# A change to a kernel

A Trainium2 kernel in Tile for eight cores. Each change is traced through the code before it is run; then its result is given, and at the end why.

## The inputs

From the reference program:

~~~python
D_MODEL = 1024
BATCH = 1
SEQ = 2048
DEPTH = 1
CTX_LEN = 256
GRID_W = 64
MIX_W = 2 * D_MODEL
SSD_W = MIX_W // 2
HY_W = MIX_W - SSD_W
SSD_HEADDIM = 64
SSD_HEADS = SSD_W // SSD_HEADDIM
SSD_GROUPS = 2
SSD_STATE = 128
SSD_CONV = 3
CHUNK = 128
HY_CONV = 3
HY_EMB = 33
HY_BANDS = (HY_EMB - 1) // 2
HY_FILT_W = 64
HY_TARGET = 1e-2
HY_FAST_PCT = 0.3
HY_SLOW_PCT = 1.5
HY_MIN_DECAY = math.log(HY_TARGET) / HY_SLOW_PCT
HY_MAX_DECAY = math.log(HY_TARGET) / HY_FAST_PCT
EPS = 1e-6
XBC_W = SSD_W + 2 * SSD_GROUPS * SSD_STATE
COL_ZS = 0
COL_XBC = COL_ZS + SSD_W
COL_DT = COL_XBC + XBC_W
COL_ZH = COL_DT + 2 * SSD_HEADS
COL_HY = COL_ZH + HY_W
IN_W = COL_HY + 3 * HY_W
kernel_name = 'hymba_ssd_hyena_prefix_dit'
~~~

The reference program's inputs, by name, type and shape, before any split over the cores:

~~~text
x: bfloat16 [1, 2048, 1024]
c: bfloat16 [1, 1024]
ctx: bfloat16 [1, 256, 1024]
c_ctx: bfloat16 [1024]
norm_w: bfloat16 [1, 1024]
ada_w: bfloat16 [1, 1024, 3072]
ada_b: bfloat16 [1, 3072]
w_in: bfloat16 [1, 1024, 6688]
ssd_conv_w: bfloat16 [1, 3, 1536]
ssd_conv_b: bfloat16 [1, 1536]
dt_bias: bfloat16 [1, 2, 16]
a_log: bfloat16 [1, 2, 16]
d_skip: bfloat16 [1, 2, 16]
hy_conv_w: bfloat16 [1, 3, 3072]
hy_conv_b: bfloat16 [1, 3072]
filt_w1: bfloat16 [1, 33, 64]
filt_b1: bfloat16 [1, 64]
filt_w2: bfloat16 [1, 64, 64]
filt_b2: bfloat16 [1, 64]
filt_w3: bfloat16 [1, 64, 64]
filt_b3: bfloat16 [1, 64]
filt_w4: bfloat16 [1, 64, 2048]
filt_freq: bfloat16 [1, 64]
hy_bias: bfloat16 [1, 1024]
gnorm_w: bfloat16 [1, 2048]
w_out: bfloat16 [1, 2048, 1024]
final_norm_w: bfloat16 [1024]
~~~

## The kernel

This version passes the check below. Parts that the changes do not touch are left out, as marked.

~~~python
import math
import numpy as np
import concourse.bass as bass
from concourse import mybir
import concourse.tile as tile
from concourse.libnrt import CoreAddress, logical_to_physical_core_id, get_dma_mask_from_physical
BF = mybir.dt.bfloat16
F32 = mybir.dt.float32
AF = mybir.ActivationFunctionType
OP = mybir.AluOpType
ALL = [list(range(8))]
EPS = 1e-6
W8 = ("core_a", "core_b", "hbm")
C_ZS, C_XBC, C_DT, C_ZH, C_HY = 0, 1024, 2560, 2592, 3616
def input_shard_spec():
    return {
        "x": (None, W8, None),
        "ctx": (None, W8, None),
        "ada_w": (None, None, W8),
        "ada_b": (None, W8),
        "dt_bias": (None, None, W8),
        "a_log": (None, None, W8),
        "d_skip": (None, None, W8),
        "hy_bias": (None, W8),
    }
def fft_consts():
# ... lines 27 to 32 left out
    for b in range(32):
        q[:, b, 0] = np.cos(2 * np.pi * n1 * b / 64)
        q[:, b, 1] = -np.sin(2 * np.pi * n1 * b / 64) if b else np.cos(np.pi * n1)
    for m in range(4):
        F1[m, :, :, :, m] = q
# ... lines 38 to 49 left out
    R = np.zeros((128, 64))
    I = np.zeros((128, 64))
# ... lines 52 to 58 left out
    sp[:, 1, 0], sp[:, 1, 64] = 0, 0
    w = np.full(32, 2.0)
    w[0] = 1.0
    Mi[0:32, 0, 0:64] = w[:, None] * np.cos(th0).T
    Mi[64:96, 0, 0:64] = -w[:, None] * np.sin(th0).T
    Mi[64, 0, 0:64] = np.cos(np.pi * n2)
    Mi[32:64, 0, 64:128] = 2 * np.cos(th3).T
    Mi[96:128, 0, 64:128] = -2 * np.sin(th3).T
    G1 = np.zeros((2, 32, 32))
    for b in range(32):
        G1[0, b] = (2 if b else 1) * np.cos(2 * np.pi * n1 * b / 64) / 4096
        G1[1, b] = (-2 * np.sin(2 * np.pi * n1 * b / 64) if b else np.cos(np.pi * n1)) / 4096
    G = np.zeros((2, 64, 2, 32))
    for m in range(2):
        G[m, :, m, :] = G1.reshape(64, 32)
    return (F1.reshape(128, 256), Mu.reshape(128, -1), Mi.reshape(128, -1),
            sp.reshape(128, -1), G.reshape(128, 64))
def perm_positions():
    j, m, n1 = np.meshgrid(np.arange(16), np.arange(4), np.arange(32), indexing="ij")
    return (64 * n1 + 4 * j + m).reshape(-1)
def kernel(tc, ins, outs):
    nc = tc.nc
    out = outs[0]
    V, A, P, T = nc.vector, nc.scalar, nc.gpsimd, nc.tensor
    pid = nc.partition_id()
    bf = np.dtype("float32")
    import ml_dtypes
    bfn = ml_dtypes.bfloat16
    F1, Mu, Mi, sp, G = fft_consts()
    L = 2048
    pos = perm_positions()
# ... lines 90 to 92 left out
    ph = (f * wv).astype(np.float64)
    feats = np.concatenate([t[:, None], np.cos(ph), -np.sin(ph)], axis=1).astype(np.float32)
    feats_p = np.ascontiguousarray(feats[pos].T)
    negt = np.ascontiguousarray(-t[pos].reshape(16, 128).T)
    deltas = np.abs(np.linspace(math.log(1e-2) / 1.5, math.log(1e-2) / 0.3, 1024, dtype=np.float32))
    k = np.arange(128)
# ... lines 99 to 101 left out
    lt = (k[:, None] < k[None, :]).astype(np.float32)
    masks = np.concatenate([le, ge, gt, lt, np.eye(128, dtype=np.float32)], axis=1)
    sgn = np.ones((128, 1), np.float32)
    sgn[:64] = -1.0
    d_F1 = nc.inline_tensor(F1.astype(bfn), name="cF1")
    Mu3 = Mu.reshape(128, 32, 128)
    Mu3 = np.concatenate([Mu3, -Mu3[:, :, 0:64]], axis=2).reshape(128, -1)
    d_Mu = nc.inline_tensor(Mu3.astype(bfn), name="cMu")
    d_Mi = nc.inline_tensor(Mi.astype(bfn), name="cMi")
    d_sp = nc.inline_tensor(sp.astype(bfn), name="csp")
    d_G = nc.inline_tensor(G.astype(bfn), name="cG")
    d_feat = nc.inline_tensor(feats_p, name="cfeat")
    d_negt = nc.inline_tensor(np.concatenate([negt, sgn], axis=1), name="cnegt")
    d_delta = nc.inline_tensor(deltas.reshape(1, 1024), name="cdelta")
    d_mask = nc.inline_tensor(masks.astype(bfn), name="cmask")
    from contextlib import ExitStack
    with ExitStack() as es:
        cp = es.enter_context(tc.sbuf_pool(name="cp", bufs=1))
        xp = es.enter_context(tc.sbuf_pool(name="xp", bufs=1))
        wk = es.enter_context(tc.sbuf_pool(name="wk", bufs=2))
        pp = es.enter_context(tc.psum_pool(name="pp", bufs=1))
        share = dict(win="A", x0="A", yo1="A", sdf="BC", zz="hpv", stt="BC", of0="hpv", of1="BC", yg1="xdt", x1="D", ys="D", o1_0="D",
                     yh="E", o1_1="E", cl="E", cvb="H", y2_1="A", xn="F", u="F", yg0="F", h3g="G", xcg="G", XTu="G", y2_0="G", xs="I", yo0="I",
                     w_bc="xdt", bc_in="hpv", w_dta="xsc", dl="BCc", cnn="junk", xdc="junk", cn="BC", ada_w="hpv", gb="src0", fnw="src1", craw="feat", gath0="H", gath1="cM")
        def sb(shape, dt, name):
            return cp.tile(shape, dt, name=name, tag=share.get(name, name))
        def wt(shape, dt, tag, bufs=2):
            return wk.tile(shape, dt, name=tag, tag=tag, bufs=bufs)
        def ps(tag, shape=(128, 512), dt=F32, bufs=None):
            if tag == "yT":
                return pp.tile(list(shape), dt, name="yT", tag="yT", bufs=2)
            return pp.tile(list(shape), dt, name=tag, tag="ps", bufs=6)
        SY, AC, PO = nc.sync, nc.scalar, nc.gpsimd
        class gated:
            def __init__(self, on):
                self.on = on
            def __enter__(self):
                state["gate"] = self.on
            def __exit__(self, *a):
                state["gate"] = None
        state = {"gate": None}
        sync_dma = SY.dma_start
        def ld(**kw):
            i = sync_dma(**kw)
            if state["gate"] is not None:
                a, b = (getattr(q, "ins", q) for q in (i, state["gate"]))
                tc.add_manual_dep(a, b.name, mybir.DependencyInfo(mybir.DependencyClass.Sync, mybir.DependencyReason.SCHED_ONLY), reason="gate")
            return i
        ada_w = sb([128, 8, 384], BF, "ada_w")
        xl = sb([128, 2, 1024], BF, "xl")
        cl = sb([32, 1024], BF, "cl")
        cvec = sb([128, 2, 8], BF, "cvec")
        adab = sb([128, 3], BF, "adab")
# ... lines 155 to 165 left out
        SY.dma_start(out=ada_w[:], in_=ins["ada_w"][0].rearrange("(k p) c -> p k c", p=128))
        PO.dma_start(out=cl[:], in_=ins["ctx"][0])
        AC.dma_start(out=adab[:], in_=ins["ada_b"][0].rearrange("(i p) -> p i", p=128))
        SY.dma_start(out=xl[:], in_=ins["x"][0].rearrange("(t p) d -> p t d", p=128))
# ... lines 170 to 198 left out
        def ldw(name, col, eng):
            w = cp.tile([128, 8, 128], BF, name=name, tag="w", bufs=4)
            ld(out=w[:], in_=w_in[:, :, bass.ds(pid * 128 + col, 128)])
            return w
        w_dt = sb([128, 8, 2, 2], BF, "w_dt")
        w_dta = sb([128, 8, 32], BF, "w_dta")
        def f32(src, shape, name):
            o = sb(shape, F32, name)
            V.tensor_copy(o[:], src[:])
            return o
        neghalf = sb([128, 2], F32, "neghalf")
        V.memset(neghalf[:], -0.5)
        def rsqrt_mean(dst, ssum, n, np_=128):
            w = ssum.shape[-1]
            V.tensor_scalar(dst, ssum, 1.0 / n, EPS, OP.mult, OP.add)
            P.tensor_tensor(dst, dst, neghalf[0:np_, 0:w], OP.pow)
        svec = sb([128, 8, 2], BF, "svec")
# ... lines 216 to 222 left out
        rc = sb([32, 1], F32, "rc")
        xn = sb([128, 2, 1024], BF, "xn")
        src0 = sb([128, 8, 160], BF, "src0")
        src1 = sb([128, 8, 128], BF, "src1")
        xg0 = xp.tile([128, 8, 8, 160], BF, name="xg0", offset=0)
        xg1 = xp.tile([128, 8, 8, 128], BF, name="xg1", offset=20480)
        sc1 = sb([64, 1], F32, "sc1")
        sc2 = sb([64, 3], F32, "sc2")
        MAGIC = 1.5 * 2.0 ** 23
        h3 = sb([64, 256], BF, "h3")
        h3g = sb([64, 8, 256], BF, "h3g")
        win = sb([128, 16, 128], BF, "win")
        ENG = mybir.EngineType
        with tc.manual_schedule(engines={ENG.DVE, ENG.Activation}):
            A.activation(svec[:].rearrange("p k i -> p i k"), cvec[:], AF.Silu)
            adps = ps("mm")
            for i in range(3):
                for kk in range(8):
                    T.matmul(adps[:, 2 * i:2 * i + 2], ada_w[:, kk, 128 * i:128 * i + 128], svec[:, kk, :], start=kk == 0, stop=kk == 7)
            ad_i = V.tensor_tensor(ad[:], adps[:, 0:6].rearrange("p (i j) -> p i j", i=3), adab[:].unsqueeze(2).broadcast_to([128, 3, 2]), OP.add)
            with tc.collective(replica_groups=ALL, shared_outs=[adg[:]], sems=1) as cc:
                inc = cc.remote_dma_broadcast_einops(adg[:], ad[:].rearrange("p i j -> p (i j)"), remote_sem=cc.sems[0], repeat="R p f -> S p R f")
                cc.wait_inc(cc.sems[0], inc, acquire=[adg[:]])
            adv = adg[:].rearrange("p r (i j) -> p (r i) j", i=3)
            with gated(ad_i):
                ld(out=w_bc[:], in_=w_in[:, :, C_XBC + 1024:C_XBC + 1536])
                for i in range(4):
# ... lines 250 to 257 left out
                ld(out=w_dta[:], in_=w_in[:, :, C_DT:C_DT + 32])
            A.activation(junk[0:32, :], cl[:], AF.Square, accum_out=ssc[:])
            A.activation(junk[:], xl[:, 0, :], AF.Square, accum_out=ss[:, 0:1])
            junk2 = sb([128, 1024], BF, "cn")
            V.scalar_tensor_tensor(junk2[:], xl[:, 1, :], 1.0, xl[:, 1, :], OP.mult, OP.mult, accum_out=ss[:, 1:2])
            rsqrt_mean(rc[:], ssc[:], 1024, 32)
            rsqrt_mean(rx[:], ss[:], 1024)
            fw1f = f32(fw1, [33, 64], "fw1f")
            fbf = f32(fb, [64, 4], "fbf")
# ... lines 267 to 270 left out
            def layer(l):
                zp = ps("mm", (64, 256))
                T.matmul(zp[:], fw1f[:] if l == 0 else fw23f[:, l - 1, :], state["cur"][:], start=True, stop=True)
                yv = wt([64, 256], F32, "t1")
                rv = wt([64, 256], F32, "t2")
                V.tensor_scalar(yv[:], zp[:], sc1[:], sc2[:, l:l + 1], OP.mult, OP.add)
                V.tensor_scalar(rv[:], yv[:], MAGIC, MAGIC, OP.add, OP.subtract)
                V.tensor_tensor(yv[:], yv[:], rv[:], OP.subtract)
                hn = h3 if l == 2 else wt([64, 256], F32, "E")
                A.activation(hn[:], yv[:], AF.Sin, scale=6.283185)
                state["cur"] = hn
# ... lines 282 to 296 left out
            def modulate(dst, src, kk, eng):
                if eng is V:
                    return V.tensor_scalar(dst, src, asc[:, kk, 0:1], adv[:, kk, 0:1], OP.mult, OP.add)
                return A.activation(dst, src, AF.Identity, scale=asc[:, kk, 0:1], bias=adv[:, kk, 0:1])
# ... lines 301 to 313 left out
        with tc.collective(replica_groups=ALL, shared_outs=[xg0[:], xg1[:], h3g[:]], sems=3) as cc:
            inc = cc.remote_dma_broadcast_einops(xg0[:].rearrange("p r k t -> p r (k t)"), src0[:].rearrange("p k t -> p (k t)"), remote_sem=cc.sems[0], repeat="R p f -> S p R f")
            inc1 = cc.remote_dma_broadcast_einops(xg1[:].rearrange("p r k t -> p r (k t)"), src1[:].rearrange("p k t -> p (k t)"), remote_sem=cc.sems[1], repeat="R p f -> S p R f")
            inc2 = cc.remote_dma_broadcast_einops(h3g[:], h3[:], remote_sem=cc.sems[2], repeat="R p f -> S p R f")
            cc.wait_inc(cc.sems[0], inc, acquire=[xg0[:]])
            cc.wait_inc(cc.sems[1], inc1, acquire=[xg1[:]])
            cc.wait_inc(cc.sems[2], inc2, acquire=[h3g[:]])
        with gated(last_src):
            ld(out=skp[:], in_=ins["hy_bias"][0:1, :])
# ... lines 323 to 336 left out
        xcg = sb([128, 8, 256], BF, "xcg")
        ones = sb([128, 128], BF, "ones")
# ... lines 339 to 341 left out
        with tc.issue_after(last_src.ins):
# ... lines 343 to 349 left out
            for q in range(4):
                for t3 in range(3):
                    V.tensor_scalar(dgc[:, q, t3, :], ident, scwf[:, t3:t3 + 1] if q == 0 else hcwf[:, q - 1, t3:t3 + 1], None, OP.mult)
        def flat(ap):
            return ap.rearrange("p a b -> p (a b)")
        hold = {}
        def g_bc():
            cvs = []
            cvb = sb([128, 4, 4, 64], F32, "cvb")
            def fin(i):
                A.activation(bc_in[:, 4 * (i % 2), 256 * (i // 2):256 * (i // 2) + 256], flat(cvs[i]), AF.Silu)
            for i in range(4):
                g, isc = i % 2, i // 2
                o = ps("mm", (128, 288))
# ... lines 364 to 379 left out
            od = ps("mm", (128, 2, 32))
# ... lines 381 to 393 left out
            with tc.collective(replica_groups=ALL, shared_outs=[bc32[:]], sems=1, stream="b") as cc:
                inc = cc.remote_dma_broadcast_einops(bc32[:], bc_in32[:], remote_sem=cc.sems[0], rearrange="R p S f -> S p R f")
                cc.wait_inc(cc.sems[0], inc, acquire=[bc32[:]])
            yield
        def Bc(ch):
            return bc[:, ch // 2, 128 * (ch % 2):128 * (ch % 2) + 128]
        def Cc(ch):
            return bc[:, ch // 2, 256 + 128 * (ch % 2):384 + 128 * (ch % 2)]
        HH = sb([128, 2, 32, 128], BF, "H")
# ... lines 403 to 407 left out
                o = ps("mm", (128, 2, 256))
# ... lines 409 to 425 left out
        def g_filt():
            sdf = sb([128, 2, 16, 128], BF, "sdf")
            sf, df = sdf[:, 0], sdf[:, 1]
            for j2 in range(8):
                hp = ps("mm", (128, 2, 2, 128))
                for jj in range(2):
                    T.matmul(flat(hp[:, jj]), h3v[:, 2 * j2 + jj, :], flat(fw4sd[:]), start=True, stop=True)
                V.tensor_tensor(sdf[:, :, 2 * j2:2 * j2 + 2, :].rearrange("p u j c -> p j u c"), hp[:],
                                win[:, 2 * j2:2 * j2 + 2, :].unsqueeze(2).broadcast_to([128, 2, 2, 128]), OP.mult)
                if j2 == 0:
                    h0 = ps("mm", (1, 128))
                    T.matmul(h0[:], h3v[:, 0, 0:1], fw4[:, 0, :], start=True, stop=True)
                    V.tensor_tensor(sf[0:1, 0, :], h0[:], skp[:], OP.add)
                    V.tensor_copy(df[0:1, 0, :], h0[:])
                if j2 % 2:
                    yield
            for XT, H, which in ((sf, Hr, 0), (df, Hi, 1)):
                res = []
                yield from g_fwd(XT, res)
                A2 = res[0]
                for b4 in range(8):
                    o = ps("mm", (128, 4, 128))
                    for bb in range(4):
                        b = 4 * b4 + bb
                        if b == 0:
                            T.matmul(o[:, bb, :], csp[:, which, :], A2[:, b, :], start=True, stop=True)
                            continue
                        T.matmul(o[0:64, bb, :], cMu[:, b, 64 * which:64 * which + 64], A2[:, b, :], start=True, stop=True)
                    if b4 == 0:
                        A.activation(H[:, 0, :], o[:, 0, :], AF.Copy, scale=1.0 - 2 * which)
                    lo = 0 if b4 else 1
                    if b4 % 2 == 0:
                        V.tensor_scalar(H[0:64, 4 * b4 + lo:4 * b4 + 4, :], o[0:64, lo:4], 1.0 - 2 * which, None, OP.mult)
                    else:
                        A.activation(H[0:64, 4 * b4:4 * b4 + 4, :], o[0:64], AF.Copy, scale=1.0 - 2 * which)
                    if b4 % 4 == 3:
                        lo = 1 if b4 == 3 else 16
                        SY.dma_start(out=H[64:128, lo:4 * b4 + 4, :], in_=H[0:64, lo:4 * b4 + 4, :])
                    if b4 % 2:
                        yield
        def proj(w, c, rh):
            o = ps("mm", (128, 512))
            for kk in range(8):
                if c == 0:
                    rhs = xg0[:, 4 * rh:4 * rh + 4, kk, 32:160]
                else:
                    rhs = xg1[:, 4 * rh:4 * rh + 4, kk, :]
                T.matmul(o[:], w[:, kk, :], rhs, start=kk == 0, stop=kk == 7)
            return o
        def tview(tl, c, rh):
            return tl[:, 1024 * c + 512 * rh:1024 * c + 512 * rh + 512]
        def g_conv(w, q, fin):
            pend = None
            def conv(c, rh, yb):
                o2 = ps("mm", (128, 8, 64))
                T.matmul(o2[:], dgc[:, q, 1, :], yb[:], start=True, stop=False, skip_group_check=True)
                T.matmul(o2[:, :, 1:64], dgc[:, q, 0, :], yb[:, :, 0:63], start=False, stop=False, skip_group_check=True)
                T.matmul(o2[:, :, 0:63], dgc[:, q, 2, :], yb[:, :, 1:64], start=False, stop=True, skip_group_check=True)
                fin(c, rh, flat(o2[:]))
# ... lines 485 to 495 left out
        def g_gate(w, dst):
            for c in range(2):
                for rh in range(2):
                    o = proj(w, c, rh)
                    A.activation(tview(dst, c, rh), o[:], AF.Silu)
                    yield
        def tok(tl, ch):
            off = 1024 * (ch % 2) + 128 * (ch // 2)
            return tl[:, off:off + 128]
        xs = sb([128, 2048], BF, "xs")
# ... lines 506 to 517 left out
        gwf = sb([128, 2], F32, "gwf")
        dsum = sb([128, 1], F32, "dsum")
        def g_dt():
            P.tensor_copy(xcg[:].rearrange("p k (r t) -> p k r t", r=8), xg0[:, :, :, 0:32].rearrange("p r k t -> p k r t"))
            with tc.issue_after(hold["last_bc"].ins):
                V.tensor_copy(gwf[:], gw[:])
                V.tensor_tensor(dsum[:], dsk[:, 0:1], dsk[:, 1:2], OP.add)
            yield from g_conv(w_xs, 0, lambda c, rh, o: A.activation(tview(xs, c, rh), o, AF.Silu, bias=scbf[:]))
            dtp = ps("mm", (128, 2, 4))
            for m in range(2):
                for kk in range(8):
                    T.matmul(dtp[:, m, :], xcg[:, kk, 128 * m:128 * m + 128], w_dt[:, kk].rearrange("p d h -> p (d h)"), start=kk == 0, stop=kk == 7)
            bias = dtb[:].rearrange("p d h -> p (d h)")
            V.tensor_tensor(dt[:, 16:18], dtp[:], bias.unsqueeze(1).broadcast_to([128, 2, 4]), OP.add)
            V.tensor_tensor(dt[:, 0:16].rearrange("p (r t) e -> p r t e", t=2), bc32[:, :, 292:300].rearrange("p r (t e) -> p r t e", t=2),
                            bias.unsqueeze(1).unsqueeze(1).broadcast_to([128, 8, 2, 4]), OP.add)
            V.tensor_scalar(dn[:], dt[:], -1.0, None, OP.mult)
            V.tensor_tensor(dn[:], dt[:], dn[:], OP.min)
            o = ps("mm", (128, 256))
            for kk in range(8):
                T.matmul(o[:], w_xs[:, kk, :], xcg[:, kk, :], start=kk == 0, stop=kk == 7)
            V.tensor_copy(craw[:].rearrange("p i (r t) -> p i r t", r=8), bc[:, :, 512:576].rearrange("p r (i t) -> p i r t", i=2))
            V.tensor_copy(cpar[:].rearrange("p i t -> p (i t)"), bc[:, 0, 576:584])
            cvs = []
            for src, w0, w1, w2, b in ((o[:], scwf[:, 0:1], scwf[:, 1:2], scwf[:, 2:3], scbf[:]),
                                       *((craw[:, i, :], cpar[:, i, 0:1], cpar[:, i, 1:2], cpar[:, i, 2:3], cpar[:, i, 3:4]) for i in range(2))):
                cv = wt([128, 256], F32, "cvx", bufs=3)
                A.activation(cv[:], src, AF.Identity, bias=b, scale=w1)
                V.scalar_tensor_tensor(cv[:, 1:256], src[:, 0:255], w0, cv[:, 1:256], OP.mult, OP.add)
                V.scalar_tensor_tensor(cv[:, 0:255], src[:, 1:256], w2, cv[:, 0:255], OP.mult, OP.add)
                cvs.append(cv)
            yield
            for cv, dst in zip(cvs, (xsc[:], BCc[:, 0, :], BCc[:, 1, :])):
                A.activation(dst, cv[:], AF.Silu)
            A.activation(dn[:], dn[:], AF.Exp)
            A.activation(aneg[:], alg[:].rearrange("p d h -> p (d h)"), AF.Exp)
            A.activation(dn[:], dn[:], AF.Ln, bias=1.0)
            V.scalar_tensor_tensor(dt[:], dt[:], 0.0, dn[:], OP.max, OP.add)
            V.scalar_tensor_tensor(abf[:], dt[:], -1.0, aneg[:].unsqueeze(1).broadcast_to([128, 18, 4]), OP.mult, OP.mult)
            yield
            cum = ps("mm", (128, 5, 72))
            ab2 = abf[:].rearrange("p c e -> p (c e)")
            for i, m in enumerate([mk[:, 2, :], mk[:, 3, :], mk[:, 0, :], mk[:, 1, :], ones[:]]):
                T.matmul(cum[:, i, :], m, ab2, start=True, stop=True)
            cmv = cum[:].rearrange("p i (c d h) -> p i c d h", d=2, h=2)
            tev = te[:].rearrange("p c (d h) -> p c d h", d=2)
            for d in range(2):
                A.activation(tev[:, :, d, :], cmv[:, d, :, d, :], AF.Exp)
                A.activation(eev[:, :, d, :], cmv[:, 2 + d, :, d, :], AF.Exp)
            A.activation(dec[:].rearrange("p c e -> p (c e)"), cum[:, 4, :], AF.Exp)
            yield
        def g_states():
            xdt = hold["xdt"] = sb([128, 16, 2, 128], BF, "xdt")
            stt = hold["stt"] = sb([128, 18, 256], BF, "stt")
            xdc = sb([128, 2, 2, 128], BF, "xdc")
            pend = None
            def fin(c0, n, bt, xe):
                for q2 in range(0, n, 2):
                    so = ps("ss", (128, 2, 256))
                    for q in range(2):
                        T.matmul(so[:, q, :], bt[:, q2 + q, :], xe[:, q2 + q, :], start=True, stop=True)
                    A.activation(stt[:, c0 + q2:c0 + q2 + 2, :], so[:], AF.Copy)
            for grp in ([16, 17], [0, 1, 2, 3], [12, 13, 14, 15], [4, 5, 6, 7], [8, 9, 10, 11]):
                n, c0 = len(grp), grp[0]
                xt = ps("tp", (128, 4, 2, 128), BF)
                for q, ch in enumerate(grp):
                    if ch < 16:
                        xc, bcc = tok(xs, ch), Bc(ch)
                    else:
                        xc, bcc = xsc[:, 128 * (ch - 16):128 * (ch - 15)], BCc[:, 0, 128 * (ch - 16):128 * (ch - 15)]
                    T.transpose(xt[:, q, 0, :], xc, ident)
                    T.transpose(xt[:, q, 1, :], bcc, ident)
                bt = wt([128, 4, 128], BF, "bt", bufs=2)
                V.tensor_copy(bt[:, 0:n], xt[:, 0:n, 1, :])
                xd = xdc[:] if c0 == 16 else xdt[:, c0:c0 + n]
                for d in range(2):
                    V.tensor_tensor(xd[:, :, d, :].rearrange("p c (h q) -> p c h q", h=2),
                                    xt[:, 0:n, 0, :].rearrange("p c (h q) -> p c h q", h=2),
                                    dt[:, c0:c0 + n, 2 * d:2 * d + 2].unsqueeze(3).broadcast_to([128, n, 2, 64]), OP.mult)
                xe = wt([128, 4, 256], BF, "am", bufs=2)
                P.tensor_tensor(xe[:, 0:n].rearrange("p c (e q) -> p (c e) q", e=4), xd.rearrange("p c d (h q) -> p (c d h) q", h=2),
                                te[:, c0:c0 + n].rearrange("p c e -> p (c e)").unsqueeze(2).broadcast_to([128, 4 * n, 64]), OP.mult)
                yield
                if pend:
                    fin(*pend)
                pend = (c0, n, bt, xe)
            yield
            fin(*pend)
            hold["hpv"] = stt
            orders = [[16, 17] + list(range(16)), [17, 16] + list(range(15, -1, -1))]
            prevs = [stt[:, orders[d][0], 128 * d:128 * d + 128] for d in range(2)]
            for n in range(1, 18):
                for d in range(2):
                    ch, prev = orders[d][n], prevs[d]
                    if n < 17:
                        nxt = wt([128, 128], F32, f"st{d}", bufs=3)
                        for h in range(2):
                            hs, dc = slice(64 * h, 64 * h + 64), dec[:, ch, 2 * d + h:2 * d + h + 1]
                            V.scalar_tensor_tensor(nxt[:, hs], prev[:, hs], dc, stt[:, ch, 128 * d + 64 * h:128 * d + 64 * h + 64], OP.mult, OP.add)
                    if ch < 16:
                        P.tensor_copy(stt[:, ch, 128 * d:128 * d + 128], prev)
                    prevs[d] = nxt[:]
            yield
        gb = []
        def g_gb():
            gb.append(sb([128, 1024], BF, "gb"))
            for hf in range(2):
                o = ps("mm")
                for kk in range(4):
                    dg = wt([128, 128], BF, "dg")
                    with tc.issue_after(hold["last_bc"].ins):
                        V.tensor_scalar(dg[:], ident, adv[:, 16 + 4 * hf + kk, 0:1], None, OP.mult)
                    T.matmul(o[:, 128 * kk:128 * kk + 128], ones[:], dg[:], start=True, stop=True)
                A.activation(gb[0][:, 512 * hf:512 * hf + 512], o[:], AF.Copy)
                yield
        x1 = sb([128, 2048], BF, "x1")
        u = sb([128, 2048], BF, "u")
        uw = u[:].rearrange("p (q r c a) -> p c a r q", r=8, c=2, a=2)
        def fin_v(c, rh, o):
            o2 = o.rearrange("p (r a q) -> p a r q", r=4, a=2)
            for a in range(2):
                V.scalar_tensor_tensor(uw[:, c, a, 4 * rh:4 * rh + 4], o2[:, a], hcbf[:, 2:3],
                                       tview(x1, c, rh).rearrange("p (r a q) -> p a r q", r=4, a=2)[:, a], OP.add, OP.mult)
        def g_x1v():
            yield from g_conv(w_x1, 2, lambda c, rh, o: A.activation(tview(x1, c, rh), o, AF.Identity, bias=hcbf[:, 1:2]))
            yield from g_conv(w_v, 3, fin_v)
        def g_spec():
            XTu = sb([128, 16, 128], BF, "XTu")
            uv = u[:].rearrange("p (j q) -> p j q", j=16)
            for j8 in range(2):
                o = ps("tp", (128, 8, 128), BF)
                for j in range(8):
                    T.transpose(o[:, j, :], uv[:, 8 * j8 + j], ident)
                V.tensor_copy(XTu[:, 8 * j8:8 * j8 + 8, :], o[:])
                yield
            res = []
            yield from g_fwd(XTu, res)
            A2 = res[0]
            Y = hold["Y"] = wt([128, 32, 128], BF, "big8", bufs=2)
            for b4 in range(8):
                o1 = ps("mm", (128, 4, 128))
                o2 = ps("mm", (128, 4, 128))
                for bb in range(4):
                    b = 4 * b4 + bb
                    T.matmul(o1[:, bb, :], cMu[:, b, 0:128], A2[:, b, :], start=True, stop=True)
                for bb in range(4):
                    b = 4 * b4 + bb
                    T.matmul(o2[:, bb, :], cMu[:, b, 64:192], A2[:, b, :], start=True, stop=True)
                t1 = wt([128, 4, 128], BF, "t1")
                t2 = wt([128, 4, 128], BF, "t2")
                V.tensor_tensor(t1[:], o1[:], Hr[:, 4 * b4:4 * b4 + 4, :], OP.mult)
                V.tensor_tensor(t2[:], o2[:], Hi[:, 4 * b4:4 * b4 + 4, :], OP.mult)
                P.tensor_tensor(Y[:, 4 * b4:4 * b4 + 4, :], t1[:], t2[:], OP.add)
                yield
        yg32 = [None, None]
        yo32 = [None, None]
        rrs = [None, None]
        def exchange(i):
            yo32[i] = sb([128, 8, 130], F32, f"yo{i}")
            with tc.collective(replica_groups=ALL, shared_outs=[yo32[i][:]], sems=1, stream=f"y{i}") as cc:
                inc = cc.remote_dma_broadcast_einops(yo32[i][:], yg32[i][:], remote_sem=cc.sems[0], rearrange="R p S f -> S p R f")
                cc.wait_inc(cc.sems[0], inc, acquire=[yo32[i][:]])
            sst = wt([128, 2], F32, "sst")
            V.tensor_reduce(sst[:], yo32[i][:, :, 128:130].rearrange("p r e -> p e r"), axis=mybir.AxisListType.X, op=OP.add)
            rrs[i] = wt([128, 2], F32, "rr")
            rsqrt_mean(rrs[i][:], sst[:], 1024)
        def g_ssd(zs):
            xdt, hpv = hold["xdt"], hold["hpv"]
            ys = sb([128, 2048], BF, "ys")
            yg32[0] = sb([128, 8, 130], F32, "yg0")
            yg = yg32[0][:].bitcast(BF)
            y2 = sb([128, 2048], BF, "y2_0")
            pend = []
            yTs = {}
            def close(c4):
                sl = slice(512 * c4, 512 * c4 + 512)
                V.scalar_tensor_tensor(ys[:, sl], xs[:, sl], dsum[:], yTs[c4][:], OP.mult, OP.add)
                V.tensor_tensor(ys[:, sl], ys[:, sl], zs[:, sl], OP.mult)
                c, r4 = c4 // 2, 4 * (c4 % 2)
                V.tensor_scalar(yg[:, r4:r4 + 4, 128 * c:128 * c + 128], ys[:, sl].rearrange("p (r t) -> p r t", r=4), gwf[:, 0:1], None, OP.mult)
                A.activation(y2[:, sl], ys[:, sl], AF.Square)
            def sums(c4):
                c, r4 = c4 // 2, 4 * (c4 % 2)
                so = ps("mm", (128, 4))
                for q in range(4):
                    T.matmul(so[:, q:q + 1], y2[:, 512 * c4 + 128 * q:512 * c4 + 128 * q + 128], ones[:, 0:1], start=True, stop=True)
                V.tensor_copy(yg32[0][:, r4:r4 + 4, 128 + c], so[:])
            def fin(c4, cq, ch, M, ti):
                if cq == 0:
                    yTs[c4] = ps("yT", (128, 512))
                yc = yTs[c4][:, 128 * cq:128 * cq + 128]
                for h in range(2):
                    for d in range(2):
                        T.matmul(yc[64 * h:64 * h + 64, :], xdt[:, ch, d, 64 * h:64 * h + 64], M[:, d, h, :], start=d == 0, stop=False, skip_group_check=True)
                for d in range(2):
                    T.matmul(yc, ti[:, d].rearrange("p h q -> p (h q)"), ident, start=False, stop=d == 1, skip_group_check=True)
                if cq == 3:
                    close(c4)
            for c4 in range(4):
                for cq in range(4):
                    ch = 8 * (c4 % 2) + 2 * cq + c4 // 2
                    if cq % 2 == 0:
                        am = wt([128, 2, 2, 2, 128], BF, "am", bufs=2)
                        c0 = 8 * (c4 % 2) + 2 * cq + c4 // 2
                        for d in range(2):
# ... lines 723 to 725 left out
                    for d in range(2):
                        T.matmul(flat(sg[:, d]), mk[:, 2 + d, :], flat(am[:, cq % 2, d]), start=True, stop=True)
                    gi = ps("tp", (128, 512))
                    T.matmul(gi[:, 0:128], Bc(ch), Cc(ch), start=True, stop=True)
                    T.matmul(gi[:, 128:384], Cc(ch), hpv[:, ch, :], start=True, stop=True)
                    E = wt([128, 2, 2, 128], BF, "E")
                    A.activation(E[:], sg[:], AF.Exp)
                    gm = wt([128, 2, 128], BF, "gm")
                    V.tensor_tensor(gm[:], gi[:, 0:128].unsqueeze(1).broadcast_to([128, 2, 128]), mk[:, 0:2, :], OP.mult)
                    ti = wt([128, 2, 2, 64], BF, "ti", bufs=3)
                    V.tensor_tensor(ti[:], gi[:, 128:384].rearrange("p (d h q) -> p d h q", d=2, h=2),
                                    eev[:, ch].unsqueeze(3).broadcast_to([128, 2, 2, 64]), OP.mult)
                    M = wt([128, 2, 2, 128], BF, "M", bufs=3)
# ... lines 739 to 750 left out
            sums(3)
            exchange(0)
            yield
        def g_x0(zh):
            x0 = hold["x0"] = sb([128, 2048], BF, "x0")
            yield from g_conv(w_x0, 1, lambda c, rh, o: V.scalar_tensor_tensor(tview(x0, c, rh), o, hcbf[:, 0:1], tview(zh, c, rh), OP.add, OP.mult))
        def g_inv():
            Y, x0 = hold["Y"], hold["x0"]
            Bs = wt([128, 64, 2, 32], BF, "big8", bufs=2)
            for b4 in range(8):
                o = ps("mm", (128, 4, 2, 64))
                for bb in range(4):
                    T.matmul(o[:, bb].rearrange("p r n -> p (r n)"), Y[:, 4 * b4 + bb, :], cMi[:, 4 * b4 + bb, :], start=True, stop=True)
                dst = Bs[:, :, :, 4 * b4:4 * b4 + 4].rearrange("p n r b -> p r n b")
                src = o[:].rearrange("p b r n -> p r n b")
                for rr_ in range(2):
                    if b4 % 2:
                        A.activation(dst[:, rr_], src[:, rr_], AF.Copy)
                    else:
                        V.tensor_copy(dst[:, rr_], src[:, rr_])
                yield
            Bt = wt([128, 32, 128], BF, "big8", bufs=2)
            for b8 in range(4):
                o = ps("tp", (128, 8, 128), BF)
                for b in range(8):
                    m = 8 * b8 + b
                    T.transpose(o[:, b, :], Bs[:, 2 * m:2 * m + 2].rearrange("p n r b -> p (n r b)"), ident)
                V.tensor_copy(Bt[:, 8 * b8:8 * b8 + 8, :], o[:])
                yield
            yh = sb([128, 2048], BF, "yh")
            y2 = sb([128, 2048], BF, "y2_1")
            yg32[1] = sb([128, 8, 130], F32, "yg1")
            yg = yg32[1][:].bitcast(BF)
            for m8 in range(4):
                o = ps("mm", (128, 16, 32))
                for m in range(8):
                    T.matmul(flat(o[:, 2 * m:2 * m + 2, :]), Bt[:, 8 * m8 + m, :], cG[:], start=True, stop=True)
                for c in range(2):
                    dv = yh[:, 1024 * c:1024 * c + 1024].rearrange("p (r a n) -> p r a n", r=8, a=2)[:, :, :, 16 * m8:16 * m8 + 16]
                    xv = x0[:, 1024 * c:1024 * c + 1024].rearrange("p (r a n) -> p r a n", r=8, a=2)[:, :, :, 16 * m8:16 * m8 + 16]
                    ov = o[:].rearrange("p n (r c a) -> p c r a n", r=8, c=2)[:, c]
                    V.tensor_tensor(dv, ov, xv, OP.mult)
                if m8 < 3:
                    yield
            for c in range(2):
                sl = slice(1024 * c, 1024 * c + 1024)
                V.tensor_scalar(yg[:, :, 128 * c:128 * c + 128], yh[:, sl].rearrange("p (r t) -> p r t", r=8), gwf[:, 1:2], None, OP.mult)
                A.activation(y2[:, sl], yh[:, sl], AF.Square)
            yield
            so = ps("mm", (128, 2, 8))
            for b in range(16):
                T.matmul(so[:, b // 8, b % 8:b % 8 + 1], y2[:, 128 * b:128 * b + 128], ones[:, 0:1], start=True, stop=True)
            V.tensor_copy(yg32[1][:, :, 128:130].rearrange("p s t -> p t s"), so[:])
            exchange(1)
            yield
        def g_oproj(i, tt, wo, o1):
            for hf in range(2):
                o = ps("mm")
                yv = yo32[i][:].bitcast(BF)
                for R in range(8):
                    T.matmul(o[:], yv[:, R, 128 * tt:128 * tt + 128], wo[:, 8 * i + R, 512 * hf:512 * hf + 512], start=R == 0, stop=R == 7)
                sl = slice(512 * hf, 512 * hf + 512)
                tg = wt([128, 512], F32, "am")
                V.scalar_tensor_tensor(tg[:], o[:], rrs[i][:, tt:tt + 1], gb[0][:, sl], OP.mult, OP.mult)
                V.tensor_tensor(o1[:, sl], tg[:], xl[:, tt, sl] if i == 0 else o1[:, sl], OP.add)
                yield
        def drive(*gens):
            live = list(gens)
            while live:
                for it in list(live):
                    g, n = it
                    for _ in range(n):
                        try:
                            next(g)
                        except StopIteration:
                            live.remove(it)
                            break
        def take(g, n):
            for _ in range(n):
                if next(g, "end") == "end":
                    return
        with tc.manual_schedule(engines={ENG.PE, ENG.Activation}):
            drive((g_bc(), 1))
            with gated(hold["last_bc"]):
                w_x1 = ldw("w_x1", C_HY + 1024, SY)
                w_v = ldw("w_v", C_HY + 2048, SY)
                ld(out=cM[:, 0:6144], in_=d_Mu[:, :])
                w_x0 = ldw("w_x0", C_HY, SY)
                cG = sb([128, 64], BF, "cG")
                ld(out=cG[:], in_=d_G[:, :])
                ld(out=cM[:, 6144:10240], in_=d_Mi[:, :])
            filt, gdt, gx = g_filt(), g_dt(), g_x1v()
            take(gdt, 2)
            for _ in range(3):
                take(filt, 1)
                take(gdt, 1)
            while True:
                take(filt, 4)
                take(gx, 1)
                if next(gdt, "end") == "end":
                    break
            gst = g_states()
            n = 0
            while True:
                if next(gst, "end") == "end":
                    break
                n += 1
                take(filt, 4)
                if n > 2:
                    take(gx, 1)
            drive((filt, 2), (gx, 1))
            drive((g_gb(), 1))
            w_zs = ldw("w_zs", C_ZS, SY)
            w_zh = ldw("w_zh", C_ZH, SY)
            spec = g_spec()
            zz = sb([128, 2, 2048], BF, "zz")
            zs, zh = zz[:, 0], zz[:, 1]
            def g_z():
                yield from g_gate(w_zs, zs)
                yield from g_gate(w_zh, zh)
            drive((spec, 2), (g_z(), 1))
            wo = xp.tile([128, 16, 1024], BF, name="wo", offset=0)
            def g_x0inv():
                yield from g_x0(zh)
                wor = ins["w_out"][0].rearrange("(k p) c -> p k c", p=128)
                for i in range(4):
                    SY.dma_start(out=wo[:, 4 * i:4 * i + 4, :], in_=wor[:, 4 * i:4 * i + 4, :])
                yield from g_inv()
            tail = g_x0inv()
            ssd = g_ssd(zs)
            n = 0
            while True:
                if next(ssd, "end") == "end":
                    break
                n += 1
                if n % 2 == 0 or n > 12:
                    take(tail, 1)
            fnw = sb([128, 1024], BF, "fnw")
            SY.dma_start(out=fnw[:], in_=ins["final_norm_w"][:].unsqueeze(0).broadcast_to([128, 1024]))
            o1t = [sb([128, 1024], F32, f"o1_{tt}") for tt in range(2)]
            def g_os():
                for tt in range(2):
                    yield from g_oproj(0, tt, wo, o1t[tt])
            drive((tail, 3), (g_os(), 1))
            gath = []
            for tt in range(2):
                g32 = sb([128, 4096], F32, f"gath{tt}")
                gath.append(g32[:].bitcast(BF).rearrange("p (r d) -> p r d", r=8))
            ofs = []
            for tt in range(2):
                o1 = o1t[tt]
                fs = wt([128, 2], F32, "fs")
                fj = sb([128, 1024], BF, "junk")
                hf = 0
                for _ in g_oproj(1, tt, wo, o1):
                    sl = slice(512 * hf, 512 * hf + 512)
                    A.activation(fj[:, sl], o1[:, sl], AF.Square, accum_out=fs[:, hf:hf + 1])
                    V.tensor_tensor(o1[:, sl], o1[:, sl], fnw[:, sl], OP.mult)
                    hf += 1
                fr = wt([128, 1], F32, "frr")
                V.tensor_tensor(fr[:], fs[:, 0:1], fs[:, 1:2], OP.add)
                rsqrt_mean(fr[:], fr[:], 1024)
                of = sb([128, 1024], BF, f"of{tt}")
                V.tensor_scalar(of[:, 0:512], o1[:, 0:512], fr[:], None, OP.mult)
                A.activation(of[:, 512:1024], o1[:, 512:1024], AF.Copy, scale=fr[:])
                ofs.append(of)
        orv = out[0].rearrange("(r t p) d -> t p r d", r=8, t=2)
        for tt in range(2):
            with tc.collective(replica_groups=ALL, shared_outs=[gath[tt]], sems=2, stream=f"o{tt}") as cc:
                for arm in tc.SwitchCoreId([mybir.EngineType.Pool], n=128):
                    l0 = arm.logical - arm.logical % 8
                    to = logical_to_physical_core_id(l0, arm.node_id_4)
                    peer = CoreAddress.from_physical(to)
                    R = arm.logical % 8
                    if R:
                        for hf in range(2):
                            sl = slice(512 * hf, 512 * hf + 512)
                            cc.remote_dma(gath[tt][:, hf * 4 + R // 2, 512 * (R % 2):512 * (R % 2) + 512], ofs[tt][:, sl], remote_sem=cc.sems[hf],
                                          pid=peer.pnc, routing_id=peer.rid, dma_engine_mask=get_dma_mask_from_physical(arm.pa.phys, to))
                    else:
                        cc.wait_entry_barrier(synchronizes=[gath[tt]])
                        tot = 0
                        for q in range(1, 8):
                            fr_ = logical_to_physical_core_id(l0 + q, arm.node_id_4)
                            tot += bin(get_dma_mask_from_physical(fr_, to)).count("1")
                        for hf in range(2):
                            cc.wait_inc(cc.sems[hf], tot, acquire=[gath[tt][:, 4 * hf:4 * hf + 4]])
            with tc.If(pid == 0):
                SY.dma_start(out=orv[tt, :, 0], in_=ofs[tt][:])
                for hf in range(2):
                    gv = gath[tt][:, 4 * hf:4 * hf + 4].rearrange("p a (b d) -> p (a b) d", b=2)
                    SY.dma_start(out=orv[tt, :, 1:8, 512 * hf:512 * hf + 512], in_=gv[:, 1:8])
~~~

## The check

Each version is built for the chip and then run in the instruction-level simulator with its race detector on. The run must end, and the outputs must be finite and agree with the reference within bounds. A version can fail by a data race, a semaphore race, a deadlock, NaN or inf, wrong values, a read of memory that it has not written, or a refusal by the build. The simulator fills memory that was never written with NaN and refuses most reads of bytes that still belong to an earlier tile. Tile gives a tile its slot at its first write; tiles of one tag take their slots in the order in which the code first writes them, while other ready work may be reordered; a deadlock over slots is found when the kernel is built.

## Change 1, to the kernel above

~~~diff
--- before.py
+++ after.py
@@ -71,6 +71,7 @@
     G = np.zeros((2, 64, 2, 32))
     for m in range(2):
         G[m, :, m, :] = G1.reshape(64, 32)
+    G = G.reshape(2, 64, 2, 8, 2, 2).transpose(0, 1, 4, 2, 3, 5)
     return (F1.reshape(128, 256), Mu.reshape(128, -1), Mi.reshape(128, -1),
             sp.reshape(128, -1), G.reshape(128, 64))
 def perm_positions():
@@ -121,7 +122,7 @@
         wk = es.enter_context(tc.sbuf_pool(name="wk", bufs=2))
         pp = es.enter_context(tc.psum_pool(name="pp", bufs=1))
         share = dict(win="A", x0="A", yo1="A", sdf="BC", zz="hpv", stt="BC", of0="hpv", of1="BC", yg1="xdt", x1="D", ys="D", o1_0="D",
-                     yh="E", o1_1="E", cl="E", cvb="H", y2_1="A", xn="F", u="F", yg0="F", h3g="G", xcg="G", XTu="G", y2_0="G", xs="I", yo0="I",
+                     yh="E", o1_1="E", cl="E", cvb="H", y2_1="H", xn="F", u="F", yg0="F", h3g="G", xcg="G", XTu="G", y2_0="G", xs="I", yo0="I",
                      w_bc="xdt", bc_in="hpv", w_dta="xsc", dl="BCc", cnn="junk", xdc="junk", cn="BC", ada_w="hpv", gb="src0", fnw="src1", craw="feat", gath0="H", gath1="cM")
         def sb(shape, dt, name):
             return cp.tile(shape, dt, name=name, tag=share.get(name, name))
@@ -672,6 +673,7 @@
         yg32 = [None, None]
         yo32 = [None, None]
         rrs = [None, None]
+        rrh = [None, None]
         def exchange(i):
             yo32[i] = sb([128, 8, 130], F32, f"yo{i}")
             with tc.collective(replica_groups=ALL, shared_outs=[yo32[i][:]], sems=1, stream=f"y{i}") as cc:
@@ -694,7 +696,7 @@
                 V.scalar_tensor_tensor(ys[:, sl], xs[:, sl], dsum[:], yTs[c4][:], OP.mult, OP.add)
                 V.tensor_tensor(ys[:, sl], ys[:, sl], zs[:, sl], OP.mult)
                 c, r4 = c4 // 2, 4 * (c4 % 2)
-                V.tensor_scalar(yg[:, r4:r4 + 4, 128 * c:128 * c + 128], ys[:, sl].rearrange("p (r t) -> p r t", r=4), gwf[:, 0:1], None, OP.mult)
+                A.activation(yg[:, r4:r4 + 4, 128 * c:128 * c + 128], ys[:, sl].rearrange("p (r t) -> p r t", r=4), AF.Copy, scale=gwf[:, 0:1])
                 A.activation(y2[:, sl], ys[:, sl], AF.Square)
             def sums(c4):
                 c, r4 = c4 // 2, 4 * (c4 % 2)
@@ -775,43 +777,62 @@
                 for b in range(8):
                     m = 8 * b8 + b
                     T.transpose(o[:, b, :], Bs[:, 2 * m:2 * m + 2].rearrange("p n r b -> p (n r b)"), ident)
-                V.tensor_copy(Bt[:, 8 * b8:8 * b8 + 8, :], o[:])
+                if b8 % 2:
+                    A.activation(Bt[:, 8 * b8:8 * b8 + 8, :], o[:], AF.Copy)
+                else:
+                    V.tensor_copy(Bt[:, 8 * b8:8 * b8 + 8, :], o[:])
                 yield
             yh = sb([128, 2048], BF, "yh")
             y2 = sb([128, 2048], BF, "y2_1")
-            yg32[1] = sb([128, 8, 130], F32, "yg1")
-            yg = yg32[1][:].bitcast(BF)
-            for m8 in range(4):
-                o = ps("mm", (128, 16, 32))
-                for m in range(8):
-                    T.matmul(flat(o[:, 2 * m:2 * m + 2, :]), Bt[:, 8 * m8 + m, :], cG[:], start=True, stop=True)
-                for c in range(2):
-                    dv = yh[:, 1024 * c:1024 * c + 1024].rearrange("p (r a n) -> p r a n", r=8, a=2)[:, :, :, 16 * m8:16 * m8 + 16]
-                    xv = x0[:, 1024 * c:1024 * c + 1024].rearrange("p (r a n) -> p r a n", r=8, a=2)[:, :, :, 16 * m8:16 * m8 + 16]
-                    ov = o[:].rearrange("p n (r c a) -> p c r a n", r=8, c=2)[:, c]
-                    V.tensor_tensor(dv, ov, xv, OP.mult)
-                if m8 < 3:
-                    yield
-            for c in range(2):
+            yg32[1] = sb([128, 2, 8, 65], F32, "yg1")
+            yo32[1] = sb([128, 2, 8, 65], F32, "yo1")
+            def last(c, m16):
+                o = ps("mm", (128, 32, 16))
+                for m in range(16):
+                    T.matmul(flat(o[:, 2 * m:2 * m + 2, :]), Bt[:, 16 * m16 + m, :], cG[:, 32 * c:32 * c + 32], start=True, stop=True)
+                dv = yh[:, 1024 * c:1024 * c + 1024].rearrange("p (q n) -> p q n", n=64)[:, :, 32 * m16:32 * m16 + 32]
+                xv = x0[:, 1024 * c:1024 * c + 1024].rearrange("p (q n) -> p q n", n=64)[:, :, 32 * m16:32 * m16 + 32]
+                V.tensor_tensor(dv, o[:].rearrange("p n q -> p q n"), xv, OP.mult)
+            def gate(c):
                 sl = slice(1024 * c, 1024 * c + 1024)
-                V.tensor_scalar(yg[:, :, 128 * c:128 * c + 128], yh[:, sl].rearrange("p (r t) -> p r t", r=8), gwf[:, 1:2], None, OP.mult)
                 A.activation(y2[:, sl], yh[:, sl], AF.Square)
-            yield
-            so = ps("mm", (128, 2, 8))
-            for b in range(16):
-                T.matmul(so[:, b // 8, b % 8:b % 8 + 1], y2[:, 128 * b:128 * b + 128], ones[:, 0:1], start=True, stop=True)
-            V.tensor_copy(yg32[1][:, :, 128:130].rearrange("p s t -> p t s"), so[:])
-            exchange(1)
+                V.tensor_scalar(yg32[1][:, c].bitcast(BF)[:, :, 0:128], yh[:, sl].rearrange("p (r t) -> p r t", r=8), gwf[:, 1:2], None, OP.mult)
+            def send(c):
+                so = ps("mm", (128, 8))
+                for b in range(8):
+                    T.matmul(so[:, b:b + 1], y2[:, 1024 * c + 128 * b:1024 * c + 128 * b + 128], ones[:, 0:1], start=True, stop=True)
+                V.tensor_copy(yg32[1][:, c, :, 64], so[:])
+                with tc.collective(replica_groups=ALL, shared_outs=[yo32[1][:, c]], sems=1, stream=f"h{c}") as cc:
+                    inc = cc.remote_dma_broadcast_einops(yo32[1][:, c], yg32[1][:, c], remote_sem=cc.sems[0], rearrange="R p S f -> S p R f")
+                    cc.wait_inc(cc.sems[0], inc, acquire=[yo32[1][:, c]])
+                sst = wt([128, 1], F32, "sst")
+                V.tensor_reduce(sst[:], yo32[1][:, c, :, 64], axis=mybir.AxisListType.X, op=OP.add)
+                rrh[c] = wt([128, 1], F32, "rr")
+                rsqrt_mean(rrh[c][:], sst[:], 1024)
+            last(0, 0)
+            yield
+            last(0, 1)
+            gate(0)
+            yield
+            last(1, 0)
+            yield
+            send(0)
+            yield
+            last(1, 1)
+            gate(1)
+            yield
+            yield
+            send(1)
             yield
         def g_oproj(i, tt, wo, o1):
             for hf in range(2):
                 o = ps("mm")
-                yv = yo32[i][:].bitcast(BF)
+                yv = (yo32[1][:, tt] if i else yo32[0][:]).bitcast(BF)
                 for R in range(8):
-                    T.matmul(o[:], yv[:, R, 128 * tt:128 * tt + 128], wo[:, 8 * i + R, 512 * hf:512 * hf + 512], start=R == 0, stop=R == 7)
+                    T.matmul(o[:], yv[:, R, 0:128] if i else yv[:, R, 128 * tt:128 * tt + 128], wo[:, 8 * i + R, 512 * hf:512 * hf + 512], start=R == 0, stop=R == 7)
                 sl = slice(512 * hf, 512 * hf + 512)
                 tg = wt([128, 512], F32, "am")
-                V.scalar_tensor_tensor(tg[:], o[:], rrs[i][:, tt:tt + 1], gb[0][:, sl], OP.mult, OP.mult)
+                V.scalar_tensor_tensor(tg[:], o[:], rrh[tt][:] if i else rrs[0][:, tt:tt + 1], gb[0][:, sl], OP.mult, OP.mult)
                 V.tensor_tensor(o1[:, sl], tg[:], xl[:, tt, sl] if i == 0 else o1[:, sl], OP.add)
                 yield
         def drive(*gens):
@@ -841,25 +862,22 @@
                 ld(out=cM[:, 6144:10240], in_=d_Mi[:, :])
             filt, gdt, gx = g_filt(), g_dt(), g_x1v()
             take(gdt, 2)
-            for _ in range(3):
-                take(filt, 1)
+            for n in range(3):
+                take(filt, 1 + n // 2)
                 take(gdt, 1)
             while True:
                 take(filt, 4)
                 take(gx, 1)
                 if next(gdt, "end") == "end":
                     break
+            drive((g_gb(), 1))
             gst = g_states()
-            n = 0
             while True:
                 if next(gst, "end") == "end":
                     break
-                n += 1
                 take(filt, 4)
-                if n > 2:
-                    take(gx, 1)
-            drive((filt, 2), (gx, 1))
-            drive((g_gb(), 1))
+                take(gx, 1)
+            drive((filt, 4), (gx, 1))
             w_zs = ldw("w_zs", C_ZS, SY)
             w_zh = ldw("w_zh", C_ZH, SY)
             spec = g_spec()
@@ -868,10 +886,19 @@
             def g_z():
                 yield from g_gate(w_zs, zs)
                 yield from g_gate(w_zh, zh)
-            drive((spec, 2), (g_z(), 1))
+            gz, gx0 = g_z(), g_x0(zh)
+            take(gz, 6)
+            n = 0
+            while True:
+                if next(spec, "end") == "end":
+                    break
+                n += 1
+                if n % 4 == 0:
+                    take(gz, 1)
+            drive((gz, 1))
             wo = xp.tile([128, 16, 1024], BF, name="wo", offset=0)
             def g_x0inv():
-                yield from g_x0(zh)
+                yield from gx0
                 wor = ins["w_out"][0].rearrange("(k p) c -> p k c", p=128)
                 for i in range(4):
                     SY.dma_start(out=wo[:, 4 * i:4 * i + 4, :], in_=wor[:, 4 * i:4 * i + 4, :])
@@ -896,8 +923,10 @@
             for tt in range(2):
                 g32 = sb([128, 4096], F32, f"gath{tt}")
                 gath.append(g32[:].bitcast(BF).rearrange("p (r d) -> p r d", r=8))
-            ofs = []
-            for tt in range(2):
+        ofs = []
+        orv = out[0].rearrange("(r t p) d -> t p r d", r=8, t=2)
+        for tt in range(2):
+            with tc.manual_schedule(engines={ENG.PE, ENG.Activation}):
                 o1 = o1t[tt]
                 fs = wt([128, 2], F32, "fs")
                 fj = sb([128, 1024], BF, "junk")
@@ -914,8 +943,6 @@
                 V.tensor_scalar(of[:, 0:512], o1[:, 0:512], fr[:], None, OP.mult)
                 A.activation(of[:, 512:1024], o1[:, 512:1024], AF.Copy, scale=fr[:])
                 ofs.append(of)
-        orv = out[0].rearrange("(r t p) d -> t p r d", r=8, t=2)
-        for tt in range(2):
             with tc.collective(replica_groups=ALL, shared_outs=[gath[tt]], sems=2, stream=f"o{tt}") as cc:
                 for arm in tc.SwitchCoreId([mybir.EngineType.Pool], n=128):
                     l0 = arm.logical - arm.logical % 8
~~~

### Trace

1. Hunks in order.
 - `fft_consts`: the columns of G are permuted.
 - `share`: `y2_1` moves from tag A to tag H.
 - `rrh` is a new list.
 - `close`: the gating copy into `yg0` moves from Vector to Activation.
 - `g_inv`: half the `Bt` copies go to Activation. The last stage becomes `last`/`gate`/`send` per token half c, with `yg1`/`yo1` as [128,2,8,65] and streams h0 and h1.
 - `g_oproj`: new operands for i=1.
 - Driver: one more `filt` step, `g_gb` before `g_states`, `gx` earlier, and `gz` ahead of `spec`.
 - End: each tt gets a manual block followed at once by its collective.

2. Permutation of G. The last axis n1 is split (8,2,2) as (r,c,a), so n1 = 4r+2c+a. The transpose gives [m,k,c,m',r,a], and `G.reshape(128, 64)` puts element (c,m',r,a) at column 32c+16m'+2r+a. `cG[:, 32 * c:32 * c + 32]` is then m' by q with q=2r+a. The target `flat(o[:, 2 * m:2 * m + 2, :])` is 2 by 16, also 32 wide. For m16=0, m=0, rows n=0,1 come from `Bt[0]`; for m=15, rows 30,31. For m16=1, `Bt[16 * m16 + m]` runs 16 to 31 and n2 = 32+n. `dv` picks `[:, :, 32*m16 : +32]` of "(q n)", address 1024c+64q+n. The old view "(r a n)" had the same address. The old `ov` split "(r c a)" selects the same c. The values agree.

3. The tile `o` (128,32,16) in F32 is 2048 bytes, one bank. Each matmul has `start=True, stop=True` on disjoint columns, and nothing accumulates later, so clearing the bank's bits does no harm. The Trainium skill says that such a clear changes bits, not data.

4. Layout of the exchange. `yg32[1][:, c].bitcast(BF)` is [128,8,130]; `[:, :, 0:128]` covers floats 0 to 63 of each row and float 64 holds the sum written by `V.tensor_copy(yg32[1][:, c, :, 64], so[:])`, shapes 128x8 on both sides. `so[:, b]` sums y2 tokens 128b to 128b+127 of half c, which is row r=b. The receiver reads `yv[:, R, 0:128]` from half tt, and `rrh[tt]` reduces float 64 over eight sources. Previously half c sat at 128*c and the statistic in column 128+c; the meaning is unchanged. Every byte read has a writer: gating by V, the sum by V, then the broadcast.

5. Does the broadcast of half 0 race with V writing half 1 of `yg1`, or with the remote writes to half 1 of `yo1`? Half 0 is floats 0 to 519 per partition and half 1 is 520 to 1039. They are disjoint, and each reduce follows its own `cc.wait_inc(... acquire=[yo32[1][:, c]])`. No overlap exists.

6. Tag A, one slot: win, x0, yo1. `yo1` is first written by the collective in `send(0)`, but `last(1, 1)` reads `x0` afterwards in the code. Can this become a cycle? The h0 broadcast must wait until x0 is released, so until the V multiply of `last(1, 1)`. That multiply needs PE matmuls on `Bt` and `cG`, a "ps" bank, and `yh`. PE follows code order; before those matmuls come only the `so` matmuls of `send(0)`, which read y2. None reads yo1. Activation's `gate(1)` needs yh only. Vector and Pool are outside `engines={ENG.PE, ENG.Activation}`, so the blocked collective, its reduce and its pow can be passed by later ready work. The result is a delay, not a loop. A similar form stands in the passing code: xcg (tag G) is written by Pool in the first `g_dt` step while h3g is read by later `filt` steps.

7. Had `y2_1` stayed in A, `gate(0)` on ordered Activation would have waited for x0. In H, its predecessor is HH, last read by the V products of `g_spec`, all earlier in the code. The next H tile, gath0, is first written in the o0 collective, after the y2 reads of `send(1)`. This tag's order is acyclic.

8. Tag "rr" has two slots (pool bufs=2) and now three tiles: rrs[0], rrh[0], rrh[1]. The dangerous order would be both rrh tiles before rrs[0], because rrh is released only in `g_oproj(1)`, behind `g_oproj(0)` on PE. The ssd loop takes `tail` at n=2,4,...,12 and then at each n above 12. With a guess of about 17 yields (part of g_ssd is left out) that is about 11 tail steps. `tail` needs the g_x0 yields plus 8 plus 4 before `last(0, 0)`, so `send` lies well after `exchange(0)`. The order is rrs[0], rrh[0], rrh[1].

9. rrh[1] must wait until rrs[0] is read by the last `g_oproj(0, 1)` step. In `drive((tail, 3), (g_os(), 1))` that step may come after `send(1)` in the code. Its PE and V instructions need yo0, wo, gb and rrs[0], none of them from `send(1)`. Vector is free to run it first, so the wait is satisfied. The "sst" slots release after one V operation each.

10. `yg1` in tag xdt waits for the `fin` matmuls of g_ssd, which precede it in the code; tag E is passed to `yh` likewise. `A.activation(yg[...], AF.Copy, scale=gwf[:, 0:1])` has a [128,1] F32 scale, legal on ScalarE, written in `g_dt`. It first writes yg0, whose tag F predecessor u was read out in `g_spec`. Ordered Activation therefore meets no later reader.

11. Driver. The loop `take(filt, 1 + n // 2)` gives 1, 1, 2: all four h3g steps now precede the fifth gdt step, which only helps xcg. `stt` (tag BC, first written by ordered Activation) needs sdf released; filt is one step further at that point than before. `g_gb` writes gb in src0's slot, in the code after every read of src0, by the broadcast and in `g_bc`; adv, ones and `hold["last_bc"]` exist by then. `gx` steps need w_x1 and w_v, loaded earlier.

12. `take(gz, 6)` before `spec`: zz takes tag hpv after bc_in, consumed in g_bc. `w_zs`/`w_zh` use the four-slot "w" ring after w_x1 has been drained by the drive of gx. After `drive((gz, 1))` both gates are finished, before `wo` overwrites xg0/xg1 inside `g_x0inv`, after gx0. `gx0` is advanced only there, so its projections precede the wo loads.

13. End. On core 0 the Pool wait for o0 now comes before the tt=1 work. Of the two halves of yo1 the peers' o0 sends need only half 0; they need nothing from core 0 after its o0 wait, so no cross-core cycle appears, wherever h1 is placed. o1t, wo, fnw and gath are still alive inside the ExitStack. of0 replaces zz in tag hpv and of1 replaces stt in tag BC, both read out earlier.

14. Weighing. No value error, uninitialised byte or illegal operand was found. The riskiest access is the h0 write into yo1 while x0 is still to be read; it closes because `last(1, 1)` and `gate(1)` depend on nothing from h0 and Vector and Pool are not held to code order. The remaining doubt is a slot deadlock there, or at "rr". The forecast is a pass.

Verdict before the run: it passes the check (chance of passing: 80 in 100).

### Result

The version passed the check.

## Why change 1 passed

A near version deadlocked:

~~~text
concourse.bass_interp.DeadlockException: Deadlock detected!
Tile y2_1_2247 (needed by I-2286, InstActivation from kernel.py::798) is waiting for a slot of tag 'A' of pool 'cp' (bufs=1); all of that tag's slots are held by x0_1695.
If the tiles on a line above must be live at the same time, raise bufs= for their tag or give some of them another tag.
Core 0, ins I-2319, InstMatmult from kernel.py::803 deadlocked waiting for instruction I-2286, InstActivation from kernel.py::798 to complete in instruction I-2319
Core 0, ins I-2320, InstMatmult from kernel.py::803 deadlocked waiting for instruction I-2286, InstActivation from kernel.py::798 to complete in instruction I-2320
[cut]
~~~

From that version to this one:

~~~diff
--- before.py
+++ after.py
@@ -123,5 +123,5 @@
         pp = es.enter_context(tc.psum_pool(name="pp", bufs=1))
         share = dict(win="A", x0="A", yo1="A", sdf="BC", zz="hpv", stt="BC", of0="hpv", of1="BC", yg1="xdt", x1="D", ys="D", o1_0="D",
-                     yh="E", o1_1="E", cl="E", cvb="H", y2_1="A", xn="F", u="F", yg0="F", h3g="G", xcg="G", XTu="G", y2_0="G", xs="I", yo0="I",
+                     yh="E", o1_1="E", cl="E", cvb="H", y2_1="H", xn="F", u="F", yg0="F", h3g="G", xcg="G", XTu="G", y2_0="G", xs="I", yo0="I",
                      w_bc="xdt", bc_in="hpv", w_dta="xsc", dl="BCc", cnn="junk", xdc="junk", cn="BC", ada_w="hpv", gb="src0", fnw="src1", craw="feat", gath0="H", gath1="cM")
         def sb(shape, dt, name):
~~~

It could most easily break where `gate(0)` writes `y2` while `x0` still has readers. `last(1, 0)` and `last(1, 1)` come later and both multiply by `x0`. In this version `y2_1="H"` gives `y2` the slot of `HH`, whose last printed readers, the products in `g_spec`, come earlier in the code.

The near version differs only in `y2_1="A"`. Its message says that `y2_1` waits for tag A, held by `x0`, and that I-2319 and I-2320, both matmuls, wait for the Activation I-2286. Counted from the hunk header `+777,62`, line 798 is `A.activation(y2[:, sl], yh[:, sl], AF.Square)` and line 803 the `so` matmul in `send`; the write that first needs the slot of `y2_1` is that of `gate(0)`, so the matmuls are those of `send(0)`. `engines={ENG.PE, ENG.Activation}` keeps those matmuls ahead of the matmuls of `last(1, 1)`, whose product is the last to read `x0`. So the square waits for `x0`, `x0` for `last(1, 1)`, its matmuls for `so`, and `so` for the square.

The starting kernel had `y2_1="A"` too, but there every `x0` read in the `m8` loop preceded both squares.

`yo1` still follows `x0` in A, but neither `last(1, 1)` nor `gate(1)` needs h0. The rule, a one-slot tag against fixed PE order, comes from the code and the message.

On a chip. No chip run of this version is shown, and a pass in the simulator leaves that open.

The trace in hindsight. Steps 6 and 7 decided it. Step 7 says `gate(0)` "would have waited for x0" and stops there; the wait closes into a cycle through the `so` matmuls on PE.

Steps 10 and 13 hold false words. Step 10, "tag E is passed to `yh` likewise": the tile before `yh` in E is `cl`, not anything read by the `fin` matmuls. Step 13, "the Pool wait for o0": there is none for the arrivals, since `cc.wait_inc` here executes nothing; this core's later reads and writes of the acquired parts of `gath[0]` wait.

Step 8's "about 17 yields" rests on left-out lines of `g_ssd`, which has 20 yields, so 14 tail steps. Step 6's "only the `so` matmuls" depends on the same phase, since the `yield` after `send(0)` lets the driver insert other matmuls. The pass settles both deadlock doubts of step 14 for the checker.

To carry over. When a change splits a stage into halves, recheck every one-slot tag whose old tile the second half still reads: if a new tile is written in the first half and an ordered engine must consume it before work that this last read needs, the slots close into a cycle.
